# A change to a kernel

A Trainium2 kernel in Tile for eight cores. Each change is traced through the code before it is run; then its result is given, and at the end why.

## The inputs

From the reference program:

~~~python
D_MODEL = 1024
BATCH = 1
SEQ = 512
DEPTH = 1
CHUNK = 64
Q_BLOCK = 128
MEM_LEN = 256
HEAD_DIM = 64
BR_W = 512
N_BRANCH = 4
A_HEADS = BR_W // (2 * HEAD_DIM)
F_HEADS = BR_W // HEAD_DIM
CONV_W = BR_W
CONV_K = 31
SC_W = BR_W
SC_K = 3
IN_COLS = 3 * BR_W + (3 * BR_W + F_HEADS) + 2 * CONV_W + 3 * SC_W
X_HEADS = 4
X_HEAD_DIM = 128
X_W = X_HEADS * X_HEAD_DIM
D_FF = 2816
FFN_K = 3
EPS = 1e-6
kernel_name = "hybrid_parallel_gated_streaming_encoder"
_drawn_inputs = setup_float32
def setup_float32(seed: int = 0) -> dict:
    key = jax.random.key(0)
    ks = iter(jax.random.split(key, 48))
    L, D = DEPTH, D_MODEL
    def nrm(shape, scale):
        return jax.random.normal(next(ks), shape, jnp.float32) * scale
    def gain(shape):
        return 1.0 + nrm(shape, 0.05)
    return {
        "x": nrm((BATCH, SEQ, D), 1.0),
        "mem": nrm((BATCH, MEM_LEN, D), 1.0),
        "norm_mix_pre": gain((L, D)),
        "norm_mix_post": gain((L, D)),
        "w_in": nrm((L, D, IN_COLS), D ** -0.5),
        "b_fgt": 2.0 + nrm((L, F_HEADS), 0.1),
        "lam_q1": nrm((L, HEAD_DIM), 0.1),
        "lam_k1": nrm((L, HEAD_DIM), 0.1),
        "lam_q2": nrm((L, HEAD_DIM), 0.1),
        "lam_k2": nrm((L, HEAD_DIM), 0.1),
        "diff_norm": gain((L, 2 * HEAD_DIM)),
        "b_glu": nrm((L, 2 * CONV_W), 0.02),
        "conv_dw": nrm((L, CONV_K, CONV_W), CONV_K ** -0.5),
        "conv_dw_b": nrm((L, CONV_W), 0.02),
        "conv_ln_g": gain((L, CONV_W)),
        "conv_ln_b": nrm((L, CONV_W), 0.02),
        "sc_w": nrm((L, SC_K, SC_W), SC_K ** -0.5),
        "w_branch": nrm((L, N_BRANCH, BR_W, D), BR_W ** -0.5),
        "w_gate": nrm((L, D, N_BRANCH * D), D ** -0.5),
        "b_gate": nrm((L, N_BRANCH * D), 0.02),
        "w_out": nrm((L, D, D), D ** -0.5),
        "norm_x_pre": gain((L, D)),
        "norm_x_post": gain((L, D)),
        "norm_mem": gain((L, D)),
        "w_xq": nrm((L, D, X_W), D ** -0.5),
        "w_xkv": nrm((L, D, 2 * X_W), D ** -0.5),
        "w_xo": nrm((L, X_W, D), X_W ** -0.5),
        "norm_ffn_pre": gain((L, D)),
        "norm_ffn_post": gain((L, D)),
        "w_up": nrm((L, D, 2 * D_FF), D ** -0.5),
        "ffn_dw": nrm((L, FFN_K, 2 * D_FF), FFN_K ** -0.5),
        "ffn_dw_b": nrm((L, 2 * D_FF), 0.02),
        "w_down": nrm((L, D_FF, D), D_FF ** -0.5),
    }
def setup_float32(seed=0):
    import zlib
    import numpy as np
    out = dict(_drawn_inputs(seed))
    spreads = {}
    factors = {'b_fgt': 40.664,
     'lam_q1': 200.0,
     'lam_k2': 200.0,
     'b_glu': 7.569,
     'conv_dw_b': 4.499,
     'conv_ln_g': 2.99,
     'conv_ln_b': 8.0,
     'b_gate': 8.0,
     'ffn_dw_b': 4.171,
     'diff_norm': 3.879,
     'lam_k1': 8.0}
    for name, (base, spread) in spreads.items():
        noise = np.random.default_rng([zlib.crc32(name.encode()), seed]).standard_normal(out[name].shape)
        drawn = base * np.exp(spread * noise) if base else spread * noise
        out[name] = __import__('jax').numpy.asarray(drawn.astype(out[name].dtype))
    for name, factor in factors.items():
        out[name] = (out[name] * factor).astype(out[name].dtype)
    return out
def setup_inputs():
    return {k: jnp.asarray(v).astype(jnp.bfloat16) for k, v in setup_float32(0).items()}
~~~

## The kernel

This version passes the check below. Parts that the changes do not touch are left out, as marked.

~~~python
from concourse import mybir
import concourse.bass as bass
BF = mybir.dt.bfloat16
F32 = mybir.dt.float32
A = mybir.AluOpType
ACTF = mybir.ActivationFunctionType
AX = mybir.AxisListType
G = [list(range(8))]
EPS = 1e-6
SH = ("core_a", "core_b", "hbm")
def input_shard_spec():
    return {
        "w_branch": (None, None, None, SH),
        "w_xkv": (None, None, SH),
        "w_down": (None, SH, None),
        "conv_dw": (None, None, SH),
        "conv_dw_b": (None, SH),
        "conv_ln_g": (None, SH),
        "conv_ln_b": (None, SH),
        "sc_w": (None, None, SH),
    }
def kernel(tc, ins, outs):
    nc = tc.nc
    V, S, P, T, SY = nc.vector, nc.scalar, nc.gpsimd, nc.tensor, nc.sync
    out = outs[0]
    x, mem = ins["x"][0], ins["mem"][0]
    w_in, w_gate, w_up = ins["w_in"][0], ins["w_gate"][0], ins["w_up"][0]
    S.preload_act_table_set("natural_log_exp_and_others")
    spid = nc.sync.partition_id()
# ... lines 30 to 32 left out
    def after(i, j):
        tc.add_manual_dep(i.ins, j.ins.name, dep_sync, reason="pace")
    from contextlib import ExitStack
    with ExitStack() as es:
        C = es.enter_context(tc.sbuf_pool(name="c", bufs=1))
        W = es.enter_context(tc.sbuf_pool(name="w", bufs=1))
        K = es.enter_context(tc.sbuf_pool(name="k", bufs=1))
        R = es.enter_context(tc.sbuf_pool(name="r", bufs=2))
        PM = es.enter_context(tc.psum_pool(name="pm", bufs=4))
        PT = es.enter_context(tc.psum_pool(name="pt", bufs=2))
        PS = es.enter_context(tc.psum_pool(name="ps", bufs=2))
        def mm(shape=(128, 512), dt=F32):
            return PM.tile(list(shape), dt, tag="mm", name="mm")
        def tp(shape=(128, 1024), dt=BF):
            return PT.tile(list(shape), dt, tag="tp", name="tp")
        def sm(shape=(128, 512), dt=F32):
            return PS.tile(list(shape), dt, tag="sm", name="sm")
        stall = K.tile([16, 512], F32, name="stall")
        csall = K.tile([128, 8, 2, 256], BF, name="csall")
        afall = K.tile([128, 8, 512], BF, name="afall")
        xkvall = K.tile([128, 8, 256], BF, name="xkvall")
        mixT = K.tile([128, 8, 64], BF, name="mixT")
        hfall = K.tile([128, 8, 8, 64], BF, name="hfall")
        rsb = K.tile([128, 2, 4, 512], BF, name="rsb")
        finall = K.tile([128, 8, 512], BF, name="finall")
        cc = es.enter_context(tc.collective(
            replica_groups=G, sems=10,
            shared_outs=[stall[:], csall[:], afall[:], xkvall[:], mixT[:], hfall[:], rsb[:], finall[:]]))
        def send(sem, dst, src, acq, **kw):
            inc = cc.remote_dma_broadcast_einops(dst, src, remote_sem=cc.sems[sem], **kw)
            t = cc.last_trigger
            cc.wait_inc(cc.sems[sem], inc, acquire=[acq])
            return t
        xs = W.tile([128, 4, 1024], BF, name="xs", tag="w3")
        for t in range(4):
            SY.dma_start(out=xs[:, t, :], in_=x[t * 128:(t + 1) * 128, :])
        prow = C.tile([128, 128], BF, name="prow")
        crow = C.tile([48, 64], BF, name="crow")
        P.memset(prow[:], 0.0)
        S.dma_start(out=prow[0:8, :], in_=ins["norm_mix_pre"][0].rearrange("(k p) -> k p", p=128))
        S.dma_start(out=crow[0:31, :], in_=ins["conv_dw"][0])
        S.dma_start(out=crow[31:32, :], in_=ins["conv_dw_b"][:])
        S.dma_start(out=crow[32:34, :], in_=ins["b_glu"][0].rearrange("(u c) -> u c", u=2)[:, bass.ds(apid * 64, 64)])
        S.dma_start(out=crow[34:35, :], in_=ins["conv_ln_g"][:])
        S.dma_start(out=crow[35:36, :], in_=ins["conv_ln_b"][:])
        S.dma_start(out=crow[36:39, :], in_=ins["sc_w"][0])
        wqkv = W.tile([128, 8, 386], BF, name="wqkv", tag="w1")
        w_in_r = w_in.rearrange("(k p) c -> p k c", p=128)
        base = (spid // 4) * 1536 + (spid % 4) * 128
        for i in range(3):
            SY.dma_start(out=wqkv[:, :, i * 128:(i + 1) * 128], in_=w_in_r[:, :, bass.ds(base + i * 512, 128)])
        SY.dma_start(out=wqkv[:, :, 384:386], in_=w_in_r[:, :, bass.ds((spid % 4) * 2 + 3072, 2)])
        wcs = W.tile([128, 8, 5, 64], BF, name="wcs")
        for i in range(5):
            SY.dma_start(out=wcs[:, :, i, :], in_=w_in_r[:, :, bass.ds(spid * 64 + (3080 + i * 512), 64)])
        P.dma_start(out=prow[8:16, :], in_=ins["norm_mem"][0].rearrange("(k p) -> k p", p=128))
        P.dma_start(out=prow[16:24, :], in_=ins["norm_x_pre"][0].rearrange("(k p) -> k p", p=128))
        P.dma_start(out=prow[24:32, :], in_=ins["norm_ffn_pre"][0].rearrange("(k p) -> k p", p=128))
        SY.dma_start(out=prow[32:36, :], in_=ins["b_gate"][0].rearrange("(n c) -> n c", n=4)[:, bass.ds(spid * 128, 128)])
        P.dma_start(out=prow[36:37, :], in_=ins["diff_norm"][:])
        lamt = C.tile([1, 4, 64], BF, name="lamt")
        for i, n in enumerate(("lam_q1", "lam_k1", "lam_q2", "lam_k2")):
            P.dma_start(out=lamt[:, i, :], in_=ins[n][:])
        wg = W.tile([128, 8, 4, 128], BF, name="wg", tag="w2")
        wg_r = w_gate.rearrange("(k p) c -> p k c", p=128)
        wgl = []
        for n in range(4):
            wgl.append(SY.dma_start(out=wg[:, :, n, :], in_=wg_r[:, :, bass.ds(spid * 128 + n * 1024, 128)]))
        wb = W.tile([128, 2, 4, 128], BF, name="wb")
        wbcs = W.tile([128, 8, 128], BF, name="wbcs")
        wbr = ins["w_branch"][0]
        for n in range(2):
            SY.dma_start(out=wb[:, n, :, :], in_=wbr[n].rearrange("(k p) c -> p k c", p=128))
        for n in range(2):
            SY.dma_start(out=wbcs[n * 64:(n + 1) * 64, :, :], in_=wbr[2 + n].rearrange("(k p) c -> p k c", p=64))
        FR = 40
        bup = ins["ffn_dw"][0]
        bub = ins["ffn_dw_b"][0]
        for gv in range(2):
            for kt in range(3):
                w = 128 if kt < 2 else 96
                SY.dma_start(out=prow[FR + gv * 9 + kt * 3: FR + gv * 9 + kt * 3 + 3, 0:w],
                             in_=bup[:, bass.ds(spid * 352 + (gv * 2816 + kt * 128), w)])
                SY.dma_start(out=prow[FR + 18 + gv * 3 + kt: FR + 19 + gv * 3 + kt, 0:w],
                             in_=bub.unsqueeze(0)[:, bass.ds(spid * 352 + (gv * 2816 + kt * 128), w)])
        ident = C.tile([128, 128], BF, name="ident")
        P.memset(ident[:], 1.0)
        P.affine_select(out=ident[:], in_=ident[:], pattern=[[-1, 128]], compare_op=A.is_equal, fill=0.0, base=0, channel_multiplier=1)
        identf = C.tile([128, 128], F32, name="identf")
        V.tensor_copy(identf[:], ident[:])
        tri = C.tile([128, 512], BF, name="tri")
        P.memset(tri[:], 1.0)
        P.affine_select(out=tri[:, 0:128], in_=tri[:, 0:128], pattern=[[1, 128]], compare_op=A.is_ge, fill=0.0, base=0, channel_multiplier=-1)
        mask2 = C.tile([128, 2, 128], BF, name="mask2")
        P.memset(mask2[:], 0.0)
        P.memset(mask2[0:64, 0, 64:128], -1e30)
        P.affine_select(out=mask2[:, 1, :], in_=mask2[:, 1, :], pattern=[[-1, 128]], compare_op=A.is_ge, fill=-1e30, base=0, channel_multiplier=1)
        vgrp = vpid // 4
        mask = C.tile([128, 128], BF, name="mask")
        V.tensor_copy(mask[:].unsqueeze(1), mask2[:, bass.ds(vgrp, 1), :])
        vm2 = C.tile([128, 2, 2, 128], BF, name="vm2")
# ... lines 134 to 136 left out
        vm = C.tile([128, 2, 128], BF, name="vm")
        V.tensor_copy(vm[:].unsqueeze(1), vm2[:, bass.ds(vgrp, 1), :, :])
        ftab = C.tile([128, 2], F32, name="ftab")
        P.memset(ftab[:, 0:1], 0.0)
        P.memset(ftab[:, 1:2], 1.0)
        isF = C.tile([128, 1], F32, name="isF")
        V.tensor_copy(isF[:], ftab[:, bass.ds(vgrp, 1)])
        isA = C.tile([128, 1], F32, name="isA")
        V.tensor_scalar(isA[:], isF[:], -1.0, 1.0, A.mult, A.add)
        mhalf = C.tile([128, 256], F32, name="mhalf")
        P.memset(mhalf[:], -0.5)
        epsc = C.tile([128, 1], F32, name="epsc")
        P.memset(epsc[:], EPS)
        onef = C.tile([1, 128], F32, name="onef")
        P.memset(onef[:], 1.0)
        blk2 = C.tile([128, 2], BF, name="blk2")
        P.memset(blk2[:], 0.0)
        P.memset(blk2[0:64, 0:1], 1.0)
        P.memset(blk2[64:128, 1:2], 1.0)
        l16s = C.tile([16, 2], F32, name="l16s")
        V.tensor_reduce(l16s[:], identf[0:16, 0:16].rearrange("p (r h) -> p h r", h=2), AX.X, A.add)
        l16 = C.tile([16, 2, 64], F32, name="l16")
        V.tensor_scalar(l16[:], l16s[:].unsqueeze(2).to_broadcast([16, 2, 64]), 1.0 / 512, None, A.mult)
        pairs = C.tile([128, 64], F32, name="pairs")
        V.tensor_tensor(pairs[:], identf[:, 0:64], identf[:, 64:128], A.add)
        pair = C.tile([128, 2, 64], F32, name="pair")
        V.tensor_scalar(pair[:], pairs[:].unsqueeze(1).to_broadcast([128, 2, 64]), 1.0 / 1024, None, A.mult)
        s16 = C.tile([128, 16], F32, name="s16")
        V.tensor_reduce(s16[:], identf[:].rearrange("p (r j) -> p j r", j=16), AX.X, A.add)
        sel = C.tile([128, 4, 64], BF, name="sel")
        P.memset(sel[:], 0.0)
        for m in range(4):
            V.tensor_copy(sel[:, m, m * 16:(m + 1) * 16], s16[:])
        pp1 = tp([128, 128])
        T.transpose(pp1[:, 0:8], prow[0:8, :], ident[0:8, 0:8])
        gmix = C.tile([128, 8], F32, name="gmix")
        V.tensor_copy(gmix[:], pp1[:, 0:8])
        ccp = tp([128, 128])
        T.transpose(ccp[0:64, 0:39], crow[0:39, :], ident[0:39, 0:39])
        T.transpose(ccp[64:128, 0:39], crow[0:39, :], ident[0:39, 0:39], tile_position=(0, 64))
        ccol = C.tile([128, 39], F32, name="ccol")
        V.tensor_copy(ccol[:], ccp[:, 0:39])
        chalf = C.tile([128, 39], F32, name="chalf")
        V.tensor_scalar(chalf[:], ccol[:], 0.5, None, A.mult)
        cwb = C.tile([128, 31], BF, name="cwb")
        V.tensor_scalar(cwb[:], ccp[:, 0:31], 0.5, None, A.mult)
        diag = C.tile([128, 31, 128], BF, name="diag")
        P.tensor_tensor(diag[:, 0:16, :], ident[:].unsqueeze(1).to_broadcast([128, 16, 128]),
                        cwb[:, 0:16].unsqueeze(2).to_broadcast([128, 16, 128]), A.mult)
        V.tensor_tensor(diag[:, 16:31, :], ident[:].unsqueeze(1).to_broadcast([128, 15, 128]),
                        cwb[:, 16:31].unsqueeze(2).to_broadcast([128, 15, 128]), A.mult)
        ss = C.tile([128, 4], F32, name="ss")
        rs = C.tile([128, 4], F32, name="rs")
        hT = W.tile([128, 8, 512], BF, name="hT", tag="w4")
        xn = K.tile([128, 4, 1024], BF, name="xn", tag="b1")
        for t in range(4):
            sqj = R.tile([128, 1024], BF, name="sqj", tag="st%d" % (t % 2))
            if t % 2 == 0:
                S.activation(sqj[:], xs[:, t, :], ACTF.Square, accum_out=ss[:, t:t + 1])
            else:
                V.tensor_tensor_reduce(sqj[:], xs[:, t, :], xs[:, t, :], 1.0, 0.0, A.mult, A.add, ss[:, t:t + 1])
# ... lines 198 to 207 left out
        qT = K.tile([128, 512], BF, name="qT")
        kT = K.tile([128, 512], BF, name="kT")
# ... lines 210 to 217 left out
        v0 = K.tile([128, 4, 128], BF, name="v0")
        v1 = K.tile([128, 4, 128], BF, name="v1")
        fg = K.tile([128, 4, 2], F32, name="fg")
        for b2 in range(2):
            ps = mm([128, 2, 130])
            for bb in range(2):
                b = b2 * 2 + bb
                for k in range(8):
                    T.matmul(ps[:, bb, :], lhsT=hT[:, k, b * 128:(b + 1) * 128], rhs=wqkv[:, k, 256:386], start=(k == 0), stop=(k == 7))
            V.tensor_copy(fg[:, b2 * 2:b2 * 2 + 2, :], ps[:, :, 128:130])
            V.tensor_tensor(v0[:, b2 * 2:b2 * 2 + 2, :], ps[:, :, 0:128], vm[:, 0:1, :].to_broadcast([128, 2, 128]), A.mult)
            V.tensor_tensor(v1[:, b2 * 2:b2 * 2 + 2, :], ps[:, :, 0:128], vm[:, 1:2, :].to_broadcast([128, 2, 128]), A.mult)
        bft = C.tile([128, 2], BF, name="bft")
        SY.dma_start(out=bft[:], in_=ins["b_fgt"][:, bass.ds((spid % 4) * 2, 2)].to_broadcast([128, 2]))
        f1 = C.tile([128, 4, 2], F32, name="f1")
        V.tensor_tensor(f1[:], fg[:], bft[:].unsqueeze(1).to_broadcast([128, 4, 2]), A.add)
        fa = C.tile([128, 4, 2], F32, name="fa")
        V.scalar_tensor_tensor(fa[:], f1[:], -1.0, f1[:], A.mult, A.max)
        fe = C.tile([128, 4, 2], F32, name="fe")
        S.activation(fe[:], fa[:], ACTF.Exp, scale=-1.0)
        fl = C.tile([128, 4, 2], F32, name="fl")
        lnop = S.activation(fl[:], fe[:], ACTF.Ln, bias=1.0)
# ... lines 240 to 242 left out
        fhl = C.tile([128, 2, 4, 2], BF, name="fhl")
# ... lines 244 to 246 left out
        cb = K.tile([128, 2, 512], F32, name="cb", tag="cb")
# ... lines 248 to 259 left out
        lp = C.tile([1, 2, 64], F32, name="lp")
        V.tensor_tensor(lp[:], lamt[:].rearrange("p (a b) c -> p a b c", b=2)[:, :, 0, :],
                        lamt[:].rearrange("p (a b) c -> p a b c", b=2)[:, :, 1, :], A.mult)
        lsum = C.tile([1, 2], F32, name="lsum")
        V.tensor_reduce(lsum[:], lp[:], AX.X, A.add)
        lex = C.tile([1, 2], F32, name="lex")
        S.activation(lex[:], lsum[:], ACTF.Exp)
        nlam = C.tile([1, 1], F32, name="nlam")
# ... lines 268 to 271 left out
        coeft = C.tile([128, 2], F32, name="coeft")
        P.memset(coeft[:], 1.0)
        V.tensor_copy(coeft[:, 0:1], lps[:])
        coef = C.tile([128, 1], F32, name="coef")
# ... lines 276 to 278 left out
        pcol = C.tile([128, 64], F32, name="pcol")
        V.tensor_copy(pcol[:], pp2[:, 0:64])
        bgh = C.tile([128, 4], F32, name="bgh")
        V.tensor_scalar(bgh[:], pcol[:, 32:36], 0.5, None, A.mult)
        geff = C.tile([128, 1], F32, name="geff")
        V.tensor_scalar(geff[:], pcol[:, 36:37], 0.8, None, A.mult)
        V.tensor_scalar(geff[:], geff[:], isA[:], isF[:], A.mult, A.add)
        u2 = K.tile([128, 286], BF, name="u2")
        psg = mm([128, 2, 256])
        for i in range(2):
            for k in range(8):
                for th in range(2):
                    T.matmul(psg[th * 64:(th + 1) * 64, i, :], lhsT=wcs[:, k, i, :], rhs=hT[:, k, th * 256:(th + 1) * 256],
                             start=(k == 0), stop=(k == 7), tile_position=(0, th * 64))
        glu = K.tile([128, 256], BF, name="glu")
        gl = S.activation(glu[:], psg[:, 1, :], ACTF.Tanh, bias=chalf[:, 33:34], scale=0.5)
        after(gl, lnop)
        V.tensor_scalar(glu[:], glu[:], 1.0, None, A.add)
        P.memset(u2[0:64, 0:30], 0.0)
        V.scalar_tensor_tensor(u2[:, 30:286], psg[:, 0, :], ccol[:, 32:33], glu[:], A.add, A.mult)
        V.tensor_copy(u2[64:128, 0:30], u2[0:64, 256:286])
        yT = tp([128, 4, 128])
        pT = {}
        for i in range(4):
            L = 128 * (i + 1)
            sc = [mm(), mm()]
            for c in range(2):
                T.matmul(sc[c][:, 0:L], lhsT=qT[c * 64:(c + 1) * 64, i * 128:(i + 1) * 128], rhs=kT[c * 64:(c + 1) * 64, 0:L],
# ... lines 307 to 309 left out
            rsum = R.tile([128, 2], F32, name="rsum")
            nmx = R.tile([128, 2], F32, name="nmx")
            pe = R.tile([128, 2, 512], BF, name="pe")
            av = sm([128, 2, 128])
            for c in range(2):
                st = R.tile([128, 512], F32, name="st%d" % c)
                V.tensor_tensor_reduce(st[:, 0:L], sc[c][:, 0:L], cb[:, c, 0:L], -0.125, 3e38, A.add, A.min, nmx[:, c:c + 1])
                S.activation(pe[:, c, 0:L], st[:, 0:L], ACTF.Exp, bias=nmx[:, c:c + 1], scale=-1.0, accum_out=rsum[:, c:c + 1])
            for c in range(2):
# ... lines 319 to 321 left out
                pts = R.tile([128, 4, 128], BF, name="pts%d" % c)
# ... lines 323 to 331 left out
            ya = R.tile([128, 128], F32, name="ya")
            V.tensor_scalar(ya[:], av[:, 0, :], rsum[:, 0:1], None, A.mult)
            V.scalar_tensor_tensor(ya[:], av[:, 1, :], rsum[:, 1:2], ya[:], A.mult, A.add)
            ysq = R.tile([128, 128], F32, name="ysq")
            yss = R.tile([128, 1], F32, name="yss")
# ... lines 337 to 339 left out
            yb = R.tile([128, 128], BF, name="yb")
            V.tensor_scalar(yb[:], ya[:], yss[:], None, A.mult)
            pT[i] = yb
            yt = tp([128, 128])
            T.transpose(yt[:], yb[:], ident[:])
            if i == 0:
                afT = K.tile([128, 512], BF, name="afT")
            S.activation(afT[:, i * 128:(i + 1) * 128], yt[:], ACTF.Copy, scale=geff[:])
        pc = mm([128, 256])
        for k in range(31):
            T.matmul(pc[:], lhsT=diag[:, k, :], rhs=u2[:, k:k + 256], start=(k == 0), stop=(k == 30))
        yc = K.tile([128, 2, 256], BF, name="yc")
        V.tensor_scalar(yc[:, 0, :], pc[:], ccol[:, 31:32], None, A.add)
        V.tensor_tensor(yc[:, 1, :], yc[:, 0, :], yc[:, 0, :], A.mult)
        pst = sm([2, 512])
        T.matmul(pst[:], lhsT=blk2[:], rhs=yc[:].rearrange("p a t -> p (a t)"), start=True, stop=True)
        stm = K.tile([2, 512], F32, name="stm")
        V.tensor_copy(stm[:], pst[:])
        send(0, stall[:], stm[:], stall[:], repeat="R p f -> S (R p) f")
        psx = mm([128, 2, 256])
        psc = mm([128, 256])
        for i, dst in ((2, psx[:, 0, :]), (3, psx[:, 1, :]), (4, psc[:])):
            for k in range(8):
                for th in range(2):
                    T.matmul(dst[th * 64:(th + 1) * 64, :], lhsT=wcs[:, k, i, :], rhs=hT[:, k, th * 256:(th + 1) * 256],
                             start=(k == 0), stop=(k == 7), tile_position=(0, th * 64))
        sxb = K.tile([128, 2, 256], BF, name="sxb")
        S.copy(sxb[:], psx[:])
        w2 = K.tile([128, 258], BF, name="w2")
# ... lines 369 to 371 left out
        yS = K.tile([128, 256], BF, name="yS")
# ... lines 373 to 377 left out
        t_af = send(2, afall[:], afT[:], afall[:], repeat="R p f -> S p R f")
        gate = K.tile([128, 4, 512], BF, name="gate")
        for n in range(4):
            ps = mm()
            for k in range(8):
                T.matmul(ps[:], lhsT=wg[:, k, n, :], rhs=hT[:, k, :], start=(k == 0), stop=(k == 7))
            S.activation(gate[:, n, :], ps[:], ACTF.Tanh, bias=bgh[:, n:n + 1], scale=0.5)
            V.tensor_scalar(gate[:, n, :], gate[:, n, :], 0.5, 0.5, A.mult, A.add)
        psl = sm([128, 2, 256])
        T.matmul(psl[:].rearrange("p a t -> p (a t)"), lhsT=l16[:].rearrange("p a c -> p (a c)"), rhs=stall[:], start=True, stop=True)
        m2 = K.tile([128, 256], F32, name="m2")
        S.activation(m2[:], psl[:, 0, :], ACTF.Square)
        var = K.tile([128, 256], F32, name="var")
        V.tensor_tensor(var[:], psl[:, 1, :], m2[:], A.subtract)
        V.tensor_scalar(var[:], var[:], 0.0, EPS, A.max, A.add)
        P.tensor_tensor(var[:], var[:], mhalf[:], A.pow)
        dd = K.tile([128, 256], F32, name="dd")
        V.tensor_tensor(dd[:], yc[:, 0, :], psl[:, 0, :], A.subtract)
        V.tensor_tensor(dd[:], dd[:], var[:], A.mult)
        V.tensor_scalar(dd[:], dd[:], chalf[:, 34:35], chalf[:, 35:36], A.mult, A.add)
        tc_ = K.tile([128, 256], BF, name="tc_")
        S.activation(tc_[:], dd[:], ACTF.Tanh)
        yC = K.tile([128, 256], BF, name="yC")
        V.scalar_tensor_tensor(yC[:], tc_[:], 1.0, dd[:], A.add, A.mult)
        send(3, csall[0:64], yC[:], csall[0:64], repeat="R (h c) t -> S c R h t", sizes={"h": 2})
        ms = K.tile([128, 2, 1024], BF, name="ms", tag="cb")
        ld = SY.dma_start(out=ms[:], in_=mem.rearrange("(t p) d -> p t d", p=128))
        wxkv = W.tile([128, 8, 128], BF, name="wxkv")
        SY.dma_start(out=wxkv[:], in_=ins["w_xkv"][0].rearrange("(k p) c -> p k c", p=128))
        wo = W.tile([128, 8, 1024], BF, name="wo")
        wo_r = ins["w_out"][0].rearrange("(k p) c -> p k c", p=128)
        for k in range(4):
            ld = SY.dma_start(out=wo[:, 2 * k:2 * k + 2, :], in_=wo_r[:, 2 * k:2 * k + 2, :])
        xo_ = K.tile([128, 512], BF, name="xo_")
        for h in range(2):
            SY.dma_start(out=xo_[h * 64:(h + 1) * 64, :], in_=x[bass.ds(spid * 64, 64), h * 512:(h + 1) * 512])
        gb = {}
        for n in ("norm_mix_post", "norm_x_post", "norm_ffn_post"):
            gb[n] = C.tile([128, 512], BF, name="g_" + n)
            for h in range(2):
                SY.dma_start(out=gb[n][h * 64:(h + 1) * 64, :], in_=ins[n][:, h * 512:(h + 1) * 512].to_broadcast([64, 512]))
        late = []
        wxq = W.tile([128, 8, 512], BF, name="wxq", tag="w2")
        late.append(SY.dma_start(out=wxq[:], in_=ins["w_xq"][0].rearrange("(k p) c -> p k c", p=128)))
        wxo = W.tile([128, 4, 1024], BF, name="wxo", tag="w3")
        late.append(SY.dma_start(out=wxo[:], in_=ins["w_xo"][0].rearrange("(k p) c -> p k c", p=128)))
        wu = W.tile([128, 8, 2, 352], BF, name="wu", tag="w4")
        wu_r = w_up.rearrange("(k p) c -> p k c", p=128)
        for gv in range(2):
            late.append(SY.dma_start(out=wu[:, :, gv, :], in_=wu_r[:, :, bass.ds(spid * 352 + gv * 2816, 352)]))
        wd = W.tile([128, 3, 1024], BF, name="wd", tag="w1")
        wdn = ins["w_down"][0]
        late.append(SY.dma_start(out=wd[:, 0:2, :], in_=wdn[0:256].rearrange("(k p) c -> p k c", p=128)))
        late.append(SY.dma_start(out=wd[0:96, 2, :], in_=wdn[256:352]))
        mss = C.tile([128, 2], F32, name="mss")
        mT = K.tile([128, 8, 256], BF, name="mT")
        for t in range(2):
            sqj = R.tile([128, 1024], BF, name="sqj", tag="st%d" % (t % 2))
            S.activation(sqj[:], ms[:, t, :], ACTF.Square, accum_out=mss[:, t:t + 1])
            V.tensor_scalar(mss[:, t:t + 1], mss[:, t:t + 1], 1.0 / 1024, EPS, A.mult, A.add)
            P.tensor_tensor(mss[:, t:t + 1], mss[:, t:t + 1], mhalf[:, 0:1], A.pow)
            P.tensor_scalar(ms[:, t, :], ms[:, t, :], mss[:, t:t + 1], None, A.mult)
            pt = tp([128, 8, 128])
# ... lines 441 to 446 left out
        xkvm = K.tile([128, 256], BF, name="xkvm")
        S.copy(xkvm[:], px[:])
        send(4, xkvall[:], xkvm[:], xkvall[:], repeat="R p f -> S p R f")
        mix = K.tile([128, 512], BF, name="mix")
# ... lines 451 to 456 left out
        for n in range(2):
            pr = R.tile([128, 512], BF, name="prc%d" % n, tag="pe")
# ... lines 459 to 461 left out
        for n in range(2):
            ps = mm()
            for k in range(4):
                T.matmul(ps[:], lhsT=wb[:, n, k, :], rhs=afall[:, n * 4 + k, :], start=(k == 0), stop=(k == 3))
            pr = R.tile([128, 512], BF, name="pra%d" % n, tag="pts0")
            V.tensor_tensor(pr[:], gate[:, n, :], ps[:], A.mult)
            V.tensor_tensor((prods[0] if n == 0 else mix)[:], prods[0][:], pr[:], A.add)
        t_mix = send(5, mixT[:], mix[:], mixT[:], rearrange="R p (S t) -> S p R t")
        after(late[0], t_af)
        xv = K.tile([128, 2, 512], BF, name="xv")
        for mb in range(2):
            pt = tp([128, 4, 128])
            for h in range(4):
                T.transpose(pt[:, h, :], xkvall[:, 4 + h, mb * 128:(mb + 1) * 128], ident[:])
            S.copy(xv[:, mb, :], pt[:].rearrange("p h c -> p (h c)"))
        def norm_stats(src, nm):
            sq = R.tile([128, 512], BF, name="nsq", tag="pts1")
            s1 = C.tile([128, 1], F32, name="ns1" + nm)
            S.activation(sq[:], src, ACTF.Square, accum_out=s1[:])
            p1 = sm([128, 1])
            T.matmul(p1[:], lhsT=pair[:].rearrange("p a c -> p (a c)"), rhs=s1[:], start=True, stop=True)
            r1 = C.tile([128, 1], F32, name="nr1" + nm)
            V.tensor_scalar(r1[:], p1[:], EPS, None, A.add)
            P.tensor_tensor(r1[:], r1[:], mhalf[:, 0:1], A.pow)
            return r1
        def post_norm(py, g, res, dst, nm):
            yg = K.tile([128, 512], F32, name="yg" + nm, tag="yg")
            r1 = norm_stats(py[:], nm)
            V.tensor_tensor(yg[:], py[:], g[:], A.mult)
            V.scalar_tensor_tensor(dst[:], yg[:], r1[:], res[:], A.mult, A.add)
        def pre_norm_T(xt, c0, nm):
            r2 = norm_stats(xt[:], nm)
            hx = K.tile([128, 512], BF, name="hx" + nm)
            V.tensor_scalar(hx[:], xt[:], r2[:], None, A.mult)
            pt = tp([128, 4, 2, 64])
            for j in range(4):
                T.transpose(pt[:, j].rearrange("p h t -> p (h t)"), hx[:, j * 128:(j + 1) * 128], ident[:])
            hxT = K.tile([128, 2, 4, 64], BF, name="hxT" + nm)
            V.tensor_tensor(hxT[:].rearrange("p h j t -> p j h t"), pt[:],
                            pcol[:, c0:c0 + 8].rearrange("p (h j) -> p j h", h=2).unsqueeze(3).to_broadcast([128, 4, 2, 64]), A.mult)
            return hxT
        py = mm()
# ... lines 504 to 507 left out
        x1 = K.tile([128, 512], F32, name="x1")
# ... lines 509 to 514 left out
        xq = K.tile([128, 4, 64], BF, name="xq")
# ... lines 516 to 521 left out
        xnm = C.tile([128, 2], F32, name="xnm")
        V.tensor_reduce(xnm[:], psx2[:], AX.X, A.max, negate=True)
        xp = K.tile([128, 2, 256], BF, name="xp")
        xsum = C.tile([128, 2], F32, name="xsum")
# ... lines 526 to 533 left out
        xpT = K.tile([128, 2, 2, 128], BF, name="xpT")
# ... lines 535 to 540 left out
        oxT = K.tile([128, 4, 64], BF, name="oxT")
# ... lines 542 to 547 left out
        x2 = K.tile([128, 512], F32, name="x2")
# ... lines 549 to 551 left out
        act = K.tile([128, 3, 512], BF, name="act")
        for kt in range(3):
            w = 128 if kt < 2 else 96
            uu = []
            for gv in range(2):
# ... lines 557 to 562 left out
                z = R.tile([128, 514], BF, name="z%d" % gv, tag="st%d" % gv)
                u = R.tile([128, 512], BF, name="u%d" % gv, tag=("pe", "pts0")[gv])
# ... lines 565 to 570 left out
            sg = R.tile([128, 512], BF, name="sg", tag="pts1")
# ... lines 572 to 575 left out
        dn = K.tile([128, 2, 4, 512], BF, name="dn", tag="b1")
# ... lines 577 to 592 left out
        fin = K.tile([128, 512], BF, name="fin")
# ... lines 594 to 598 left out
~~~

## The check

Each version is built for the chip and then run in the instruction-level simulator with its race detector on. The run must end, and the outputs must be finite and agree with the reference within bounds. A version can fail by a data race, a semaphore race, a deadlock, NaN or inf, wrong values, a read of memory that it has not written, or a refusal by the build. The simulator fills memory that was never written with NaN and refuses most reads of bytes that still belong to an earlier tile. Tile gives a tile its slot at its first write; tiles of one tag take their slots in the order in which the code first writes them, while other ready work may be reordered; a deadlock over slots is found when the kernel is built.

## Change 1, to the kernel above

~~~diff
--- before.py
+++ after.py
@@ -47,7 +47,7 @@
             return PT.tile(list(shape), dt, tag="tp", name="tp")
         def sm(shape=(128, 512), dt=F32):
             return PS.tile(list(shape), dt, tag="sm", name="sm")
-        stall = K.tile([16, 512], F32, name="stall")
+        stall = K.tile([128, 8, 8], F32, name="stall")
         csall = K.tile([128, 8, 2, 256], BF, name="csall")
         afall = K.tile([128, 8, 512], BF, name="afall")
         xkvall = K.tile([128, 8, 256], BF, name="xkvall")
@@ -68,8 +68,8 @@
             SY.dma_start(out=xs[:, t, :], in_=x[t * 128:(t + 1) * 128, :])
         prow = C.tile([128, 128], BF, name="prow")
         crow = C.tile([48, 64], BF, name="crow")
-        P.memset(prow[:], 0.0)
-        S.dma_start(out=prow[0:8, :], in_=ins["norm_mix_pre"][0].rearrange("(k p) -> k p", p=128))
+        prow1 = C.tile([8, 128], BF, name="prow1")
+        S.dma_start(out=prow1[:], in_=ins["norm_mix_pre"][0].rearrange("(k p) -> k p", p=128))
         S.dma_start(out=crow[0:31, :], in_=ins["conv_dw"][0])
         S.dma_start(out=crow[31:32, :], in_=ins["conv_dw_b"][:])
         S.dma_start(out=crow[32:34, :], in_=ins["b_glu"][0].rearrange("(u c) -> u c", u=2)[:, bass.ds(apid * 64, 64)])
@@ -79,32 +79,35 @@
         wqkv = W.tile([128, 8, 386], BF, name="wqkv", tag="w1")
         w_in_r = w_in.rearrange("(k p) c -> p k c", p=128)
         base = (spid // 4) * 1536 + (spid % 4) * 128
-        for i in range(3):
+        for i in (2, 0, 1):
             SY.dma_start(out=wqkv[:, :, i * 128:(i + 1) * 128], in_=w_in_r[:, :, bass.ds(base + i * 512, 128)])
-        SY.dma_start(out=wqkv[:, :, 384:386], in_=w_in_r[:, :, bass.ds((spid % 4) * 2 + 3072, 2)])
+            if i == 2:
+                SY.dma_start(out=wqkv[:, :, 384:386], in_=w_in_r[:, :, bass.ds((spid % 4) * 2 + 3072, 2)])
+        bft = C.tile([128, 2], BF, name="bft")
+        SY.dma_start(out=bft[:], in_=ins["b_fgt"][:, bass.ds((spid % 4) * 2, 2)].to_broadcast([128, 2]))
         wcs = W.tile([128, 8, 5, 64], BF, name="wcs")
-        for i in range(5):
+        def load_cs(i):
             SY.dma_start(out=wcs[:, :, i, :], in_=w_in_r[:, :, bass.ds(spid * 64 + (3080 + i * 512), 64)])
-        P.dma_start(out=prow[8:16, :], in_=ins["norm_mem"][0].rearrange("(k p) -> k p", p=128))
-        P.dma_start(out=prow[16:24, :], in_=ins["norm_x_pre"][0].rearrange("(k p) -> k p", p=128))
-        P.dma_start(out=prow[24:32, :], in_=ins["norm_ffn_pre"][0].rearrange("(k p) -> k p", p=128))
-        SY.dma_start(out=prow[32:36, :], in_=ins["b_gate"][0].rearrange("(n c) -> n c", n=4)[:, bass.ds(spid * 128, 128)])
-        P.dma_start(out=prow[36:37, :], in_=ins["diff_norm"][:])
+        load_cs(0)
+        load_cs(1)
         lamt = C.tile([1, 4, 64], BF, name="lamt")
         for i, n in enumerate(("lam_q1", "lam_k1", "lam_q2", "lam_k2")):
-            P.dma_start(out=lamt[:, i, :], in_=ins[n][:])
+            SY.dma_start(out=lamt[:, i, :], in_=ins[n][:])
+        SY.dma_start(out=prow[36:37, :], in_=ins["diff_norm"][:])
+        SY.dma_start(out=prow[32:36, :], in_=ins["b_gate"][0].rearrange("(n c) -> n c", n=4)[:, bass.ds(spid * 128, 128)])
+        for i in range(2, 5):
+            load_cs(i)
+        SY.dma_start(out=prow[8:16, :], in_=ins["norm_mem"][0].rearrange("(k p) -> k p", p=128))
+        SY.dma_start(out=prow[16:24, :], in_=ins["norm_x_pre"][0].rearrange("(k p) -> k p", p=128))
+        SY.dma_start(out=prow[24:32, :], in_=ins["norm_ffn_pre"][0].rearrange("(k p) -> k p", p=128))
         wg = W.tile([128, 8, 4, 128], BF, name="wg", tag="w2")
         wg_r = w_gate.rearrange("(k p) c -> p k c", p=128)
-        wgl = []
+        pace = []
         for n in range(4):
-            wgl.append(SY.dma_start(out=wg[:, :, n, :], in_=wg_r[:, :, bass.ds(spid * 128 + n * 1024, 128)]))
+            pace.append(SY.dma_start(out=wg[:, :, n, :], in_=wg_r[:, :, bass.ds(spid * 128 + n * 1024, 128)]))
         wb = W.tile([128, 2, 4, 128], BF, name="wb")
         wbcs = W.tile([128, 8, 128], BF, name="wbcs")
         wbr = ins["w_branch"][0]
-        for n in range(2):
-            SY.dma_start(out=wb[:, n, :, :], in_=wbr[n].rearrange("(k p) c -> p k c", p=128))
-        for n in range(2):
-            SY.dma_start(out=wbcs[n * 64:(n + 1) * 64, :, :], in_=wbr[2 + n].rearrange("(k p) c -> p k c", p=64))
         FR = 40
         bup = ins["ffn_dw"][0]
         bub = ins["ffn_dw_b"][0]
@@ -115,6 +118,8 @@
                              in_=bup[:, bass.ds(spid * 352 + (gv * 2816 + kt * 128), w)])
                 SY.dma_start(out=prow[FR + 18 + gv * 3 + kt: FR + 19 + gv * 3 + kt, 0:w],
                              in_=bub.unsqueeze(0)[:, bass.ds(spid * 352 + (gv * 2816 + kt * 128), w)])
+        mhalf = C.tile([128, 4], F32, name="mhalf")
+        P.memset(mhalf[:], -0.5)
         ident = C.tile([128, 128], BF, name="ident")
         P.memset(ident[:], 1.0)
         P.affine_select(out=ident[:], in_=ident[:], pattern=[[-1, 128]], compare_op=A.is_equal, fill=0.0, base=0, channel_multiplier=1)
@@ -143,20 +148,10 @@
         V.tensor_copy(isF[:], ftab[:, bass.ds(vgrp, 1)])
         isA = C.tile([128, 1], F32, name="isA")
         V.tensor_scalar(isA[:], isF[:], -1.0, 1.0, A.mult, A.add)
-        mhalf = C.tile([128, 256], F32, name="mhalf")
-        P.memset(mhalf[:], -0.5)
         epsc = C.tile([128, 1], F32, name="epsc")
         P.memset(epsc[:], EPS)
         onef = C.tile([1, 128], F32, name="onef")
         P.memset(onef[:], 1.0)
-        blk2 = C.tile([128, 2], BF, name="blk2")
-        P.memset(blk2[:], 0.0)
-        P.memset(blk2[0:64, 0:1], 1.0)
-        P.memset(blk2[64:128, 1:2], 1.0)
-        l16s = C.tile([16, 2], F32, name="l16s")
-        V.tensor_reduce(l16s[:], identf[0:16, 0:16].rearrange("p (r h) -> p h r", h=2), AX.X, A.add)
-        l16 = C.tile([16, 2, 64], F32, name="l16")
-        V.tensor_scalar(l16[:], l16s[:].unsqueeze(2).to_broadcast([16, 2, 64]), 1.0 / 512, None, A.mult)
         pairs = C.tile([128, 64], F32, name="pairs")
         V.tensor_tensor(pairs[:], identf[:, 0:64], identf[:, 64:128], A.add)
         pair = C.tile([128, 2, 64], F32, name="pair")
@@ -168,23 +163,9 @@
         for m in range(4):
             V.tensor_copy(sel[:, m, m * 16:(m + 1) * 16], s16[:])
         pp1 = tp([128, 128])
-        T.transpose(pp1[:, 0:8], prow[0:8, :], ident[0:8, 0:8])
+        T.transpose(pp1[:, 0:8], prow1[:], ident[0:8, 0:8])
         gmix = C.tile([128, 8], F32, name="gmix")
         V.tensor_copy(gmix[:], pp1[:, 0:8])
-        ccp = tp([128, 128])
-        T.transpose(ccp[0:64, 0:39], crow[0:39, :], ident[0:39, 0:39])
-        T.transpose(ccp[64:128, 0:39], crow[0:39, :], ident[0:39, 0:39], tile_position=(0, 64))
-        ccol = C.tile([128, 39], F32, name="ccol")
-        V.tensor_copy(ccol[:], ccp[:, 0:39])
-        chalf = C.tile([128, 39], F32, name="chalf")
-        V.tensor_scalar(chalf[:], ccol[:], 0.5, None, A.mult)
-        cwb = C.tile([128, 31], BF, name="cwb")
-        V.tensor_scalar(cwb[:], ccp[:, 0:31], 0.5, None, A.mult)
-        diag = C.tile([128, 31, 128], BF, name="diag")
-        P.tensor_tensor(diag[:, 0:16, :], ident[:].unsqueeze(1).to_broadcast([128, 16, 128]),
-                        cwb[:, 0:16].unsqueeze(2).to_broadcast([128, 16, 128]), A.mult)
-        V.tensor_tensor(diag[:, 16:31, :], ident[:].unsqueeze(1).to_broadcast([128, 15, 128]),
-                        cwb[:, 16:31].unsqueeze(2).to_broadcast([128, 15, 128]), A.mult)
         ss = C.tile([128, 4], F32, name="ss")
         rs = C.tile([128, 4], F32, name="rs")
         hT = W.tile([128, 8, 512], BF, name="hT", tag="w4")
@@ -227,8 +208,6 @@
             V.tensor_copy(fg[:, b2 * 2:b2 * 2 + 2, :], ps[:, :, 128:130])
             V.tensor_tensor(v0[:, b2 * 2:b2 * 2 + 2, :], ps[:, :, 0:128], vm[:, 0:1, :].to_broadcast([128, 2, 128]), A.mult)
             V.tensor_tensor(v1[:, b2 * 2:b2 * 2 + 2, :], ps[:, :, 0:128], vm[:, 1:2, :].to_broadcast([128, 2, 128]), A.mult)
-        bft = C.tile([128, 2], BF, name="bft")
-        SY.dma_start(out=bft[:], in_=ins["b_fgt"][:, bass.ds((spid % 4) * 2, 2)].to_broadcast([128, 2]))
         f1 = C.tile([128, 4, 2], F32, name="f1")
         V.tensor_tensor(f1[:], fg[:], bft[:].unsqueeze(1).to_broadcast([128, 4, 2]), A.add)
         fa = C.tile([128, 4, 2], F32, name="fa")
@@ -283,7 +262,24 @@
         geff = C.tile([128, 1], F32, name="geff")
         V.tensor_scalar(geff[:], pcol[:, 36:37], 0.8, None, A.mult)
         V.tensor_scalar(geff[:], geff[:], isA[:], isF[:], A.mult, A.add)
-        u2 = K.tile([128, 286], BF, name="u2")
+        ccp = tp([128, 128])
+        T.transpose(ccp[0:64, 0:39], crow[0:39, :], ident[0:39, 0:39])
+        T.transpose(ccp[64:128, 0:39], crow[0:39, :], ident[0:39, 0:39], tile_position=(0, 64))
+        ccol = C.tile([128, 39], F32, name="ccol")
+        V.tensor_copy(ccol[:], ccp[:, 0:39])
+        chalf = C.tile([128, 39], F32, name="chalf")
+        V.tensor_scalar(chalf[:], ccol[:], 0.5, None, A.mult)
+        cw = C.tile([128, 16], BF, name="cw")
+        P.memset(cw[64:128, 15:16], 0.0)
+        V.tensor_copy(cw[0:64, :], chalf[0:64, 0:31:2])
+        V.tensor_copy(cw[64:128, 0:15], chalf[64:128, 1:30:2])
+        id2 = C.tile([128, 64], BF, name="id2")
+        V.tensor_copy(id2[:], pairs[:])
+        dw2 = C.tile([128, 16, 64], BF, name="dw2")
+        V.tensor_tensor(dw2[:], id2[:].unsqueeze(1).to_broadcast([128, 16, 64]), cw[:].unsqueeze(2).to_broadcast([128, 16, 64]), A.mult)
+        cbias = C.tile([128, 1], F32, name="cbias")
+        P.memset(cbias[64:128, :], 0.0)
+        V.tensor_copy(cbias[0:64, :], ccol[0:64, 31:32])
         psg = mm([128, 2, 256])
         for i in range(2):
             for k in range(8):
@@ -294,9 +290,32 @@
         gl = S.activation(glu[:], psg[:, 1, :], ACTF.Tanh, bias=chalf[:, 33:34], scale=0.5)
         after(gl, lnop)
         V.tensor_scalar(glu[:], glu[:], 1.0, None, A.add)
+        u2 = K.tile([128, 542], BF, name="u2")
         P.memset(u2[0:64, 0:30], 0.0)
-        V.scalar_tensor_tensor(u2[:, 30:286], psg[:, 0, :], ccol[:, 32:33], glu[:], A.add, A.mult)
-        V.tensor_copy(u2[64:128, 0:30], u2[0:64, 256:286])
+        P.memset(u2[64:128, 0:29], 0.0)
+        P.memset(u2[64:128, 541:542], 0.0)
+        V.scalar_tensor_tensor(u2[0:64, 30:286], psg[0:64, 0, :], ccol[0:64, 32:33], glu[0:64, :], A.add, A.mult)
+        V.scalar_tensor_tensor(u2[64:128, 285:541], psg[64:128, 0, :], ccol[64:128, 32:33], glu[64:128, :], A.add, A.mult)
+        V.tensor_copy(u2[64:128, 29:285], u2[0:64, 30:286])
+        V.tensor_copy(u2[0:64, 286:542], u2[64:128, 285:541])
+        pc = mm()
+        for m in range(16):
+            a = m % 2
+            T.matmul(pc[a * 64:(a + 1) * 64, :], lhsT=dw2[:, m, :], rhs=u2[:, 2 * m:2 * m + 512],
+                     start=(m < 2), stop=(m >= 14), tile_position=(0, a * 64))
+        ycT = K.tile([128, 512], BF, name="ycT")
+        S.activation(ycT[:], pc[:], ACTF.Identity, bias=cbias[:])
+        pyc = sm([128, 4, 64])
+        for b in range(4):
+            T.matmul(pyc[:, b, :], lhsT=ycT[:, b * 128:(b + 1) * 128], rhs=id2[:], start=True, stop=True)
+        yv = K.tile([128, 4, 64], F32, name="yv")
+        V.tensor_copy(yv[:], pyc[:])
+        ysqc = K.tile([128, 4, 64], F32, name="ysqc")
+        S.activation(ysqc[:], pyc[:], ACTF.Square)
+        stm = C.tile([128, 2, 4], F32, name="stm")
+        V.tensor_reduce(stm[:, 0, :], yv[:], AX.X, A.add)
+        V.tensor_reduce(stm[:, 1, :], ysqc[:], AX.X, A.add)
+        send(0, stall[:], stm[:].rearrange("p a b -> p (a b)"), stall[:], repeat="R p f -> S p R f")
         yT = tp([128, 4, 128])
         pT = {}
         for i in range(4):
@@ -345,17 +364,6 @@
             if i == 0:
                 afT = K.tile([128, 512], BF, name="afT")
             S.activation(afT[:, i * 128:(i + 1) * 128], yt[:], ACTF.Copy, scale=geff[:])
-        pc = mm([128, 256])
-        for k in range(31):
-            T.matmul(pc[:], lhsT=diag[:, k, :], rhs=u2[:, k:k + 256], start=(k == 0), stop=(k == 30))
-        yc = K.tile([128, 2, 256], BF, name="yc")
-        V.tensor_scalar(yc[:, 0, :], pc[:], ccol[:, 31:32], None, A.add)
-        V.tensor_tensor(yc[:, 1, :], yc[:, 0, :], yc[:, 0, :], A.mult)
-        pst = sm([2, 512])
-        T.matmul(pst[:], lhsT=blk2[:], rhs=yc[:].rearrange("p a t -> p (a t)"), start=True, stop=True)
-        stm = K.tile([2, 512], F32, name="stm")
-        V.tensor_copy(stm[:], pst[:])
-        send(0, stall[:], stm[:], stall[:], repeat="R p f -> S (R p) f")
         psx = mm([128, 2, 256])
         psc = mm([128, 256])
         for i, dst in ((2, psx[:, 0, :]), (3, psx[:, 1, :]), (4, psc[:])):
@@ -383,31 +391,40 @@
                 T.matmul(ps[:], lhsT=wg[:, k, n, :], rhs=hT[:, k, :], start=(k == 0), stop=(k == 7))
             S.activation(gate[:, n, :], ps[:], ACTF.Tanh, bias=bgh[:, n:n + 1], scale=0.5)
             V.tensor_scalar(gate[:, n, :], gate[:, n, :], 0.5, 0.5, A.mult, A.add)
-        psl = sm([128, 2, 256])
-        T.matmul(psl[:].rearrange("p a t -> p (a t)"), lhsT=l16[:].rearrange("p a c -> p (a c)"), rhs=stall[:], start=True, stop=True)
-        m2 = K.tile([128, 256], F32, name="m2")
-        S.activation(m2[:], psl[:, 0, :], ACTF.Square)
-        var = K.tile([128, 256], F32, name="var")
-        V.tensor_tensor(var[:], psl[:, 1, :], m2[:], A.subtract)
+        stt = C.tile([128, 2, 4], F32, name="stt")
+        V.tensor_reduce(stt[:].rearrange("p a b -> p (a b)"), stall[:].rearrange("p r s -> p s r"), AX.X, A.add)
+        V.tensor_scalar(stt[:], stt[:], 1.0 / 512, None, A.mult)
+        var = C.tile([128, 4], F32, name="var")
+        V.tensor_tensor(var[:], stt[:, 0], stt[:, 0], A.mult)
+        V.tensor_tensor(var[:], stt[:, 1], var[:], A.subtract)
         V.tensor_scalar(var[:], var[:], 0.0, EPS, A.max, A.add)
         P.tensor_tensor(var[:], var[:], mhalf[:], A.pow)
-        dd = K.tile([128, 256], F32, name="dd")
-        V.tensor_tensor(dd[:], yc[:, 0, :], psl[:, 0, :], A.subtract)
-        V.tensor_tensor(dd[:], dd[:], var[:], A.mult)
-        V.tensor_scalar(dd[:], dd[:], chalf[:, 34:35], chalf[:, 35:36], A.mult, A.add)
+        yn = K.tile([128, 4, 64], BF, name="yn")
+        for b in range(4):
+            V.tensor_scalar(yn[:, b, :], yv[:, b, :], stt[:, 0, b:b + 1], var[:, b:b + 1], A.subtract, A.mult)
+        pyn = tp([128, 2, 128])
+        for b in range(4):
+            h = b // 2
+            T.transpose(pyn[h * 64:(h + 1) * 64, b % 2, :], yn[:, b, :], ident[:], tile_position=(0, h * 64))
+        dd = K.tile([128, 256], BF, name="dd")
+        V.tensor_scalar(dd[:], pyn[:].rearrange("p a t -> p (a t)"), chalf[:, 34:35], chalf[:, 35:36], A.mult, A.add)
         tc_ = K.tile([128, 256], BF, name="tc_")
         S.activation(tc_[:], dd[:], ACTF.Tanh)
         yC = K.tile([128, 256], BF, name="yC")
         V.scalar_tensor_tensor(yC[:], tc_[:], 1.0, dd[:], A.add, A.mult)
         send(3, csall[0:64], yC[:], csall[0:64], repeat="R (h c) t -> S c R h t", sizes={"h": 2})
+        for n in range(2):
+            pace.append(SY.dma_start(out=wb[:, n, :, :], in_=wbr[n].rearrange("(k p) c -> p k c", p=128)))
+        for n in range(2):
+            pace.append(SY.dma_start(out=wbcs[n * 64:(n + 1) * 64, :, :], in_=wbr[2 + n].rearrange("(k p) c -> p k c", p=64)))
         ms = K.tile([128, 2, 1024], BF, name="ms", tag="cb")
-        ld = SY.dma_start(out=ms[:], in_=mem.rearrange("(t p) d -> p t d", p=128))
+        pace.append(SY.dma_start(out=ms[:], in_=mem.rearrange("(t p) d -> p t d", p=128)))
         wxkv = W.tile([128, 8, 128], BF, name="wxkv")
-        SY.dma_start(out=wxkv[:], in_=ins["w_xkv"][0].rearrange("(k p) c -> p k c", p=128))
+        pace.append(SY.dma_start(out=wxkv[:], in_=ins["w_xkv"][0].rearrange("(k p) c -> p k c", p=128)))
         wo = W.tile([128, 8, 1024], BF, name="wo")
         wo_r = ins["w_out"][0].rearrange("(k p) c -> p k c", p=128)
         for k in range(4):
-            ld = SY.dma_start(out=wo[:, 2 * k:2 * k + 2, :], in_=wo_r[:, 2 * k:2 * k + 2, :])
+            pace.append(SY.dma_start(out=wo[:, 2 * k:2 * k + 2, :], in_=wo_r[:, 2 * k:2 * k + 2, :]))
         xo_ = K.tile([128, 512], BF, name="xo_")
         for h in range(2):
             SY.dma_start(out=xo_[h * 64:(h + 1) * 64, :], in_=x[bass.ds(spid * 64, 64), h * 512:(h + 1) * 512])
@@ -416,19 +433,25 @@
             gb[n] = C.tile([128, 512], BF, name="g_" + n)
             for h in range(2):
                 SY.dma_start(out=gb[n][h * 64:(h + 1) * 64, :], in_=ins[n][:, h * 512:(h + 1) * 512].to_broadcast([64, 512]))
-        late = []
         wxq = W.tile([128, 8, 512], BF, name="wxq", tag="w2")
-        late.append(SY.dma_start(out=wxq[:], in_=ins["w_xq"][0].rearrange("(k p) c -> p k c", p=128)))
+        wxq_r = ins["w_xq"][0].rearrange("(k p) c -> p k c", p=128)
+        for k in range(2):
+            pace.append(SY.dma_start(out=wxq[:, 4 * k:4 * k + 4], in_=wxq_r[:, 4 * k:4 * k + 4]))
         wxo = W.tile([128, 4, 1024], BF, name="wxo", tag="w3")
-        late.append(SY.dma_start(out=wxo[:], in_=ins["w_xo"][0].rearrange("(k p) c -> p k c", p=128)))
+        wxo_r = ins["w_xo"][0].rearrange("(k p) c -> p k c", p=128)
+        for k in range(2):
+            pace.append(SY.dma_start(out=wxo[:, 2 * k:2 * k + 2], in_=wxo_r[:, 2 * k:2 * k + 2]))
         wu = W.tile([128, 8, 2, 352], BF, name="wu", tag="w4")
         wu_r = w_up.rearrange("(k p) c -> p k c", p=128)
         for gv in range(2):
-            late.append(SY.dma_start(out=wu[:, :, gv, :], in_=wu_r[:, :, bass.ds(spid * 352 + gv * 2816, 352)]))
+            for k in range(2):
+                pace.append(SY.dma_start(out=wu[:, 4 * k:4 * k + 4, gv, :], in_=wu_r[:, 4 * k:4 * k + 4, bass.ds(spid * 352 + gv * 2816, 352)]))
         wd = W.tile([128, 3, 1024], BF, name="wd", tag="w1")
         wdn = ins["w_down"][0]
-        late.append(SY.dma_start(out=wd[:, 0:2, :], in_=wdn[0:256].rearrange("(k p) c -> p k c", p=128)))
-        late.append(SY.dma_start(out=wd[0:96, 2, :], in_=wdn[256:352]))
+        pace.append(SY.dma_start(out=wd[:, 0:2, :], in_=wdn[0:256].rearrange("(k p) c -> p k c", p=128)))
+        pace.append(SY.dma_start(out=wd[0:96, 2, :], in_=wdn[256:352]))
+        for a, b in zip(pace, pace[2:]):
+            after(b, a)
         mss = C.tile([128, 2], F32, name="mss")
         mT = K.tile([128, 8, 256], BF, name="mT")
         for t in range(2):
@@ -467,7 +490,6 @@
             V.tensor_tensor(pr[:], gate[:, n, :], ps[:], A.mult)
             V.tensor_tensor((prods[0] if n == 0 else mix)[:], prods[0][:], pr[:], A.add)
         t_mix = send(5, mixT[:], mix[:], mixT[:], rearrange="R p (S t) -> S p R t")
-        after(late[0], t_af)
         xv = K.tile([128, 2, 512], BF, name="xv")
         for mb in range(2):
             pt = tp([128, 4, 128])
~~~

### Trace

**Step 1. Hunks in order.**
- `stall` goes from [16,512] F32 to [128,8,8] F32.
- `P.memset(prow[:], 0.0)` is removed. The `norm_mix_pre` load moves from `prow[0:8, :]` to a new tile `prow1` [8,128].
- The loads of `wqkv`, `bft`, `wcs`, `lamt` and `prow` are reordered, mostly onto SY. The `wb` and `wbcs` loads leave this place, and `pace` replaces `wgl`.
- `mhalf` shrinks to [128,4]. `blk2`, `l16s` and `l16` are removed.
- `pp1` is transposed from `prow1`. The `ccp`/`ccol`/`chalf` block moves after `geff`. `diag` and `cwb` give way to `cw`, `id2`, `dw2` and `cbias`.
- `u2` becomes [128,542]. The convolution becomes 16 matmuls into `pc` [128,512], placed before attention, with new statistics `stm` [128,2,4] sent on semaphore 0.
- The old convolution is removed. Normalisation now works on `yv`, `stt`, `var`, `yn` and `pyn`.
- `wb`, `wbcs` and later weights join `pace`, with edges two apart. `late` and its edge on `t_af` are removed.

**Step 2. `stall` exchange.** `stm` flattened is [128,8], and `repeat="R p f -> S p R f"` fills [128,8,8], the same form as `afall`. `stall[:].rearrange("p r s -> p s r")` reduces over r, giving 8 values that fill `stt` [128,2,4]. The row width matches: 8 peers of 8 floats. The acquire names `stall[:]`, so the reduce follows the wait.

**Step 3. Who now writes `prow`?** Its rows after the change:
- rows 0 to 7: formerly `prow[0:8, :]`, now written to `prow1` only;
- rows 8:16, 16:24, 24:32: three norm loads;
- 32:36: `b_gate`; 36:37: `diff_norm`;
- 37 to 39: no load;
- from FR = 40: gv=0, kt=0 gives rows 40:43 and row 58, columns 0:128; gv=0, kt=2 gives 46:49 and row 60, but only columns 0:96, since w is 96; gv=1, kt=2 gives 55:58 and row 63, again columns 0:96.

So rows 0:8 and 37:40 are wholly unwritten, as are columns 96:128 of rows 46:49, 55:58, 60 and 63. The deleted memset was the only printed writer of these bytes. `prow` has its own default tag in pool `c` with bufs=1, so its bytes belong to no earlier tile; they keep the NaN fill.

**Step 4. Are those bytes read?** `T.transpose(pp1[:, 0:8], prow1[:], ...)` no longer reads `prow`. The filling of `pp2` lies in the omitted lines 276 to 278. What is printed is `V.tensor_copy(pcol[:], pp2[:, 0:64])`, all 64 columns over 128 partitions. Columns 0:8 of `pp2` correspond to `prow` rows 0:8: `pcol[:, 32:36]` is the gate bias from rows 32:36, and `pcol[:, 36:37]` is `diff_norm` from row 36, so column equals row. Either the transpose takes `prow` rows 0 to 63 whole, and reads the unwritten bytes, or it leaves some of `pp2` unwritten, and the copy reads those. Both ways a read meets unwritten bytes. A source starting at partition 8 is also not a row-tile start: the Trainium skill's TensorE page puts operand starts at 0, 32, 64 or 96. The three-line gap could hold no new memset of `prow`, since the diff touches none of it.

Would values matter? The gains used are `pcol[:, c0:c0 + 8]` from 8 up, and the FFN columns are likely cut to w partitions. So NaN might not reach the output if the transpose moves elements unchanged; the read itself remains, on every schedule.

**Step 5. Convolution indices.** `cw[0:64]` holds taps 0,2,...,30 (16), and `cw[64:128, 0:15]` holds 1,3,...,29 (15), with column 15 zeroed. `u2[64:128, 29:285]` copies `u2[0:64, 30:286]`, so the lower half is the upper shifted by one. The second half-sequence lands in lower 285:541 and upper 286:542. Lower 0:29 and 541 are zeroed, upper 0:30 is zeroed, so every column is written. m=0 reads 0:512, m=7 reads 14:526, m=15 reads 30:542, the exact end.

**Step 6. Accumulation in `pc`.** Even m writes partitions 0:64, odd m writes 64:128. Starts fall at m=0 and m=1, stops at 14 and 15. Two groups are open in one bank, but on the PSUM page `first_mm` clears only the quadrants written, and these are disjoint. `id2` from `pairs` adds the two halves in `pyc`; its four groups run one after another on disjoint columns, each a single matmul, so clearing bits costs nothing.

**Step 7. Normalisation.** `stt` is scaled by 1/512, and `var` takes E[y²] minus mean², clamps, and goes through pow with a [128,4] `mhalf`, matching shape. `yn` uses per-token [128,1] scalars. `pyn` places b=0,1 in partitions 0:64 and b=2,3 in 64:128, `tile_position=(0, h * 64)` agreeing with the output start. The result matches the old layout of 256 tokens per half. GpSimd sees only SBUF here: `dw2` is on V, `var` and `mhalf` are SBUF.

**Step 8. Pacing.** `after(b, a)` has the same argument order as `after(gl, lnop)`: b waits for a. Every edge runs from an earlier to a later load, so they add no cycle among themselves. `wb` and `wbcs` are written before the branch matmuls that read them. Whether omitted lines name `late`, `ld` or `wgl` cannot be seen; no printed line does after the change. Space falls, since `diag` at 7936 bytes per partition goes and `dw2` takes 2048.

**Step 9. Forecast.** The rewritten convolution and statistics hold up. The deleted memset leaves holes in `prow` that the `pp2`/`pcol` path still covers. This occurs on every schedule, early, and should be reported as a read of memory never written; a NaN report is the second possibility.

Verdict before the run: it reads memory that it has not written, or goes out of bounds (chance of passing: 7 in 100).

### Result

The version produced NaN or inf.

~~~text
concourse.bass_interp.WorkerFailure: Worker process crashed during simulation: 1 (exit code 1), 2 (exit code 1), 3 (exit code 1), 4 (exit code 1), 5 (exit code 1), 6 (exit code 1), 7 (exit code 1), 8 (exit code 1)
Worker 1 raised bass_rust.NonfiniteError: tp_434 has 1664 nan elements, 20.3125%
(The other workers' errors are in this exception's `raised`, and on stderr.)
~~~

## Trying a fix

Steps 3 and 4 found it. The 1664 NaNs in worker 1's tile tp_434 are 11 unwritten rows × 128 plus 8 short rows × 32; 20.3125% makes 8192 elements, `pp2[:, 0:64]`. `prow` needs its zero fill ahead of the loads; `prow1` needs none.

~~~diff
--- before.py
+++ after.py
@@ -69,4 +69,5 @@
         prow = C.tile([128, 128], BF, name="prow")
         crow = C.tile([48, 64], BF, name="crow")
+        P.memset(prow[:], 0.0)
         prow1 = C.tile([8, 128], BF, name="prow1")
         S.dma_start(out=prow1[:], in_=ins["norm_mix_pre"][0].rearrange("(k p) -> k p", p=128))
~~~

Every byte that the count names becomes zero before the row loads land, so the copy into `pcol` reads finite numbers. The `norm_mix_pre` load into `prow1` stays free of the memset. No space is added and the new waits run only from the memset to later loads. The run stopped before the new convolution and statistics were judged, so a second fault there is the main risk; their indices and groups recount correctly. Chance of passing: 86 in 100.

The patched version passed the check.

The run confirms that the zero fill removes the report and that the new convolution, statistics and pacing agree with the reference in the simulator; it was not run on a chip. The patch cures the fault. "the new waits run only from the memset to later loads" is false: readers of the holes wait for it too. The `prow` loads, on SY, wait for Pool's memset again; rows 64:128 are cleared without a printed reader.

## Why change 1 failed

The deciding rule comes from the check: memory never written holds NaN, and a version can fail by NaN or inf when a later instruction reads it; here the run stopped at an intermediate tile. Before the change, `P.memset(prow[:], 0.0)` cleared the whole tile ahead of the row loads, and the `norm_mix_pre` load filled rows 0:8, which became a hole only because that load also moved to `prow1`.

The exact count shows that NaN stayed in its own elements. The printed readers of `pcol` use columns 32:36, 36:37 and `c0:c0 + 8`; the values of `c0` and the FFN readers are left out. Whether what those bytes hold on a chip could reach an output cannot be settled from the printed lines.

The trace in hindsight. Step 3 decided it: its list of unwritten rows and columns sums to the message's count. Its sentence that the memset was the only printed writer of these bytes is false for rows 0:8, which the `norm_mix_pre` load also wrote before the change, and its list omits rows 64:128, also unwritten but outside that count. Step 4 followed the holes to `pp2` and `pcol`, resting on left-out lines for the transpose; the count supports a transpose of rows 0 to 63.

Step 9 is false in "should be reported as a read of memory never written": the report was of NaN elements in a `tp` tile, which it ranked second. Step 4's doubt whether NaN spreads is settled for the simulator: the count is the holes alone.

To carry over. When a change deletes a whole-tile memset or sends a load to another tile, list the rows and columns that the remaining writes cover, partial-width loads included, and compare them with what later instructions read, such as a whole-block transpose.
